# A change to a kernel

A Trainium2 kernel in raw Bass. Each change is traced through the code before it is run; then its result is given, and at the end why.

## The inputs

From the reference program:

~~~python
D_MODEL = 1024
BATCH = 1
SEQ = 256
DEPTH = 1
LRU_W = 256
LRU_BLOCKS = 4
LRU_BLOCK_W = LRU_W // LRU_BLOCKS
LRU_C = 8.0
CONV_W = 4
MLSTM_HEADS = 4
MLSTM_HEAD_DIM = 64
MLSTM_W = MLSTM_HEADS * MLSTM_HEAD_DIM
MLSTM_CHUNK = 64
SB_HEADS = 4
SB_HEAD_DIM = 64
SB_W = SB_HEADS * SB_HEAD_DIM
SB_BLOCK = 128
FF = ((8 * D_MODEL // 3 + 255) // 256) * 256
EPS = 1e-6
SPLIT_SIZES = (LRU_W, LRU_W, 2 * MLSTM_W, MLSTM_W, MLSTM_W, MLSTM_HEADS, MLSTM_HEADS,
               SB_W, SB_W, SB_W, D_MODEL, D_MODEL, D_MODEL)
IN_COLS = sum(SPLIT_SIZES)
MIX_WIDTH = D_MODEL
HEAD_DIM = 64
A_WIDTH = D_MODEL // 4
B_WIDTH = D_MODEL // 2
C_WIDTH = D_MODEL // 4
A_HEADS = A_WIDTH // HEAD_DIM
B_HEADS = B_WIDTH // HEAD_DIM
C_GROUPS = C_WIDTH // HEAD_DIM
IN_COLS_2 = 2 * A_WIDTH + 3 * B_WIDTH + 2 * C_WIDTH
CHUNK = 128
MOBA_BLOCK = 256
MOBA_TOPK = 3
Q_BLK = 64
CONV_WIDTH = 31
MEM_LEN = 256
X_HEADS = 4
X_HEAD_DIM = D_MODEL // X_HEADS
D_FF = 4 * D_MODEL
def setup_inputs(seed=0):
    out = dict(first_inputs(seed))
    for name, value in second_inputs(seed + 1).items():
        if name != "x":
            out[name + "_2"] = value
    return out
def setup_inputs(seed=0):
    import zlib
    import numpy as np
    out = dict(_drawn_inputs(seed))
    spreads = {}
    factors = {'norm_mix_g': 3.277,
     'lru_ba': 8.0,
     'lru_bx': 8.0,
     'mlstm_ig_b': 8.0,
     'norm_ffn_g': 3.388,
     'gate_ln_g_2': 3.015,
     'gate_ln_b_2': 7.552,
     'b_s_2': 5.675,
     'b_dw_2': 2.877,
     'conv_gn_b_2': 5.012}
    for name, (base, spread) in spreads.items():
        noise = np.random.default_rng([zlib.crc32(name.encode()), seed]).standard_normal(out[name].shape)
        drawn = base * np.exp(spread * noise) if base else spread * noise
        out[name] = __import__('jax').numpy.asarray(drawn.astype(out[name].dtype))
    for name, factor in factors.items():
        out[name] = (out[name] * factor).astype(out[name].dtype)
    return out
~~~

## The kernel

This version passes the check below. Parts that the changes do not touch are left out, as marked.

~~~python
from contextlib import ExitStack
import math
import concourse.bass as bass
from concourse import mybir
P = 128
T = 256
TT = T // P
D = 1024
KD = D // P
F1 = 2816
F2 = 4096
NB = 512
EPS = 1e-6
RAW = 3
SPLIT = 3
ARENA = 17466
LEAD = 2
GROUP = 2048
WARM = 12, 14, 14
DIAG = 3 * P
F32 = mybir.dt.float32
F32R = mybir.dt.float32r
ALU = mybir.AluOpType
ACT = mybir.ActivationFunctionType
AX = mybir.AxisListType
VEC_A = [("norm_mix_g", 8), ("norm_ffn_g", 8), ("pre_mix_g_2", 8), ("mem_g_2", 8), ("pre_x_g_2", 8),
         ("pre_ffn_g_2", 8), ("lru_ba", 2), ("lru_bx", 2), ("lru_lambda", 2), ("conv_lru_w", 8),
         ("conv_mlstm_w", 16), ("b_dw_2", 2), ("conv_gn_g_2", 2), ("conv_gn_b_2", 2), ("b_s_2", 4)]
VEC_OFF = {}
# ... lines 30 to 33 left out
VEC_ROWS = _n
DW_TAPS = 31
DW_ROWS = 2 * DW_TAPS
# ... lines 37 to 64 left out
    def add_kv(c):
        add(("kv", c), w["w_xkv_2"], 0, KD, [(0, c * NB, NB)], NB)
# ... lines 67 to 85 left out
class Semaphores:
    def __init__(self, new):
# ... lines 88 to 114 left out
        self.hid_t = new("hid_t")
        self.ident = new("ident")
        self.if_rows = new("if_rows")
        self.if_turned = new("if_turned")
# ... lines 119 to 163 left out
        self.post_sum = new("post_sum")
# ... lines 165 to 187 left out
        self.w_used = new("w_used")
# ... lines 189 to 214 left out
def two_blocks(nc, w, out):
# ... lines 216 to 218 left out
    with ctx:
        def sb(name, shape, dt=F32):
            return ctx.enter_context(nc.sbuf_tensor(name, shape, dt))
        def flat(ap):
            return ap.rearrange("p a b -> p (a b)")
# ... lines 224 to 239 left out
        dw = sb("dw", [P, DW_ROWS])
        ident = sb("ident", [P, P])
        block_mean = sb("block_mean", [P, P])
        if_bias = sb("if_bias", [4, 2])
# ... lines 244 to 264 left out
        SHARE = top[0]
# ... lines 266 to 272 left out
        MEM = top[0]
# ... lines 274 to 326 left out
        bank = [ctx.enter_context(nc.psum_tensor(f"bank{i}", [P, NB], F32)) for i in range(8)]
        sem = Semaphores(lambda name: ctx.enter_context(nc.semaphore(name)))
        raw_in = [ctx.enter_context(nc.semaphore(f"raw_in{s}")) for s in range(RAW)]
        def arrived(g):
            return 16 * sum(len(groups[i][0]) for i in range(g % RAW, g + 1, RAW))
        def by_pool(g):
            return g % 2 == 1 and g != 1
        def low_sem(g):
            return sem.low_by_pool if by_pool(g) else sem.low_by_dve
        def before(g):
            return sum(by_pool(i) == by_pool(g) for i in range(g + 1))
        def part(tiles, g):
            _, view, nk, width = groups[g]
            return tiles[g % len(tiles)][:, :].rearrange("p (k n) -> p k n", n=view)[:, 0:nk, 0:width]
        def split_of(kt, is_mem):
            if is_mem:
                return hid_h[kt // 4][:, kt % 4, :], hid_l[kt // 4][:, kt % 4, :]
            return act_h[:, kt, :], act_l[:, kt, :]
        def branch_of(b):
            return (hid1_h[b], hid1_l[b]) if b < 2 else (act_h[:, 4:6, :], act_l[:, 4:6, :])
        def hidden_of(c, first_ffn):
            return (hid1_h[c % 2], hid1_l[c % 2]) if first_ffn else (hid_h[c % 2], hid_l[c % 2])
        def col(name, i=0):
            return vec[:, VEC_OFF[name] + i:VEC_OFF[name] + i + 1]
        def f32(ap):
            return ap.bitcast(F32)
        def in2(ap):
            return ap.rearrange("p (a b) -> p a b", a=2)
        NORM_GAIN = ["norm_mix_g", "norm_ffn_g", "pre_mix_g_2", "mem_g_2", "pre_x_g_2", "pre_ffn_g_2"]
        X_READY_END = 4 + 4 + 2 + 3 * TT
        FINAL, POST = 6, 7
# ... lines 358 to 360 left out
            def __init__(self):
                self.steps, self.counts, self.used, self.pairs = 0, {}, 0, 0
            def seen(self, name, n=1):
                self.counts[name] = self.counts.get(name, 0) + n
                return self.counts[name]
            def step(self):
                self.steps += 1
                return self.steps
            def pair(self, back=0):
                i = 2 * ((self.pairs - 1 - back) % 2)
                return bank[i], bank[i + 1]
            def groups_of(self, key, mode):
                for g, kts in chunks[key]:
                    yield g, kts
                    self.used += 1
                self.pairs += {"W": 2, "F": 0}.get(mode, 1)
# ... lines 377 to 406 left out
        def _(pool):
# ... lines 408 to 430 left out
            def setup():
                pool.memset(ident[:, :], 0.0).then_inc(sem.pool_step, 1)
                pool.wait_ge(sem.pool_step, me.step())
                pool.affine_select(out=ident[:, :], in_=ident[:, :], compare_op=ALU.not_equal, fill=1.0, base=0,
                                   pattern=[[-1, P]], channel_multiplier=1).then_inc(sem.ident, 1)
                pool.memset(neg_half[:, :], -0.5).then_inc(sem.pool_step, 1)
                pool.wait_ge(sem.pool_step, me.step())
# ... lines 438 to 455 left out
            def norm(n):
                for t in range(TT):
                    pool.wait_ge(sem.sumsq, me.seen("sumsq", {FINAL: 2, 1: 3 - 2 * t}.get(n, 1)))
                    rsqrt(n, t, n in (FINAL, 1))
            def mlstm_cols():
                pool.wait_ge(sem.m_e, me.seen("m_e", 8))
                for a in (0, 2 * P):
                    part_e = m_e[:, :, a:a + P]
                    pool.affine_select(out=part_e, in_=part_e, compare_op=ALU.is_ge, fill=0.0, base=0,
                                       pattern=[[0, 4], [1, P]], channel_multiplier=-1).then_inc(sem.m_e_masked, 1)
            def strict(done, masked):
                pool.wait_ge(done, 4)
                for a in (0, 2 * P):
                    part_a = sb_a[:, :, a:a + P]
                    pool.affine_select(out=part_a, in_=part_a, compare_op=ALU.is_gt, fill=0.0, base=0,
                                       pattern=[[0, 4], [1, P]], channel_multiplier=-1).then_inc(masked, 1)
# ... lines 472 to 485 left out
            def ln_rstd():
                pool.wait_ge(sem.ln_stat, me.seen("ln_stat", 2))
                v = tiny[:, 17:20:2]
                pool.tensor_scalar(v, v, EPS, None, ALU.add).then_inc(sem.pool_step, 1)
                pool.wait_ge(sem.pool_step, me.step())
                pool.tensor_tensor(rstd[:, 24:26], v, neg_half[:, 0:2], ALU.pow).then_inc(sem.ln_rstd, 1)
            def merge_1():
                for c in range(2):
                    for t in range(TT):
                        pool.wait_ge(sem.merge, 4 + 2 * c + t + 1)
                        m = xn[:, t, c * NB:(c + 1) * NB]
                        pool.tensor_tensor(m, m, share_1[2 * c + t], ALU.add).then_inc(sem.merged_1, 1)
            def post_norm(i):
                for t in range(TT):
                    pool.wait_ge(sem.post_sum, me.seen("post_sum", 2 if i == 2 else 3 - 2 * t))
                    rsqrt(POST + i, t, True)
            def ahead_of(key, mode, hold=False):
                for g, _ in me.groups_of(key, mode):
                    if not (hold and g == chunks[key][-1][0]):
                        split_low(g + LEAD + 1)
# ... lines 506 to 576 left out
            def f(dst, src, func, **k):
                return act.activation(dst, src, func, **k)
            def split_high(upto):
                while split[0] < min(upto, n_groups):
                    g = split[0]
                    split[0] += 1
                    act.wait_ge(raw_in[g % RAW], arrived(g))
                    if g >= SPLIT:
                        act.wait_ge(sem.w_used, g - SPLIT + 1)
                    f(part(high, g), part(raw, g), ACT.Copy).then_inc(sem.w_high, 1)
            def setup():
                act.dma_start(x[:, 0, :], w["x"][0:P, :]).then_inc(sem.x_in, 16)
            def load_row(name):
                act.dma_start(row_g[:, :], w[name].partition_broadcast(P)).then_inc(sem.row_in, 16)
            def gain_0():
                act.wait_ge(sem.gain_turned, 1)
                f(vec[:, 0:KD], bank[4][:, 0:KD], ACT.Copy).then_inc(sem.vec_out, 1)
                act.wait_ge(sem.vec_out, me.seen("vec_out"))
            def vectors():
                act.wait_ge(sem.vec_turned, me.seen("vec_turned", 2))
                f(vec[:, KD:VEC_ROWS], bank[4][:, KD:VEC_ROWS], ACT.Copy).then_inc(sem.vec_out, 1)
                f(dw[:, :], bank[4][:, P:P + DW_ROWS], ACT.Copy).then_inc(sem.vec_out, 1)
                act.wait_ge(sem.vec_out, me.seen("vec_out", 2))
                lam = vec[:, VEC_OFF["lru_lambda"]:VEC_OFF["lru_lambda"] + 2]
                f(tiny[:, 0:2], lam, ACT.Abs).then_inc(sem.act_step, 1)
                act.wait_ge(sem.act_step, me.step())
                f(tiny[:, 2:4], tiny[:, 0:2], ACT.Exp, scale=-1.0).then_inc(sem.lam_e, 1)
            def square(src, t, c, junk, done):
                f(junk, src, ACT.Square, scale=1 / math.sqrt(D), accum_out=sums[:, t, c:c + 1]).then_inc(done, 1)
# ... lines 606 to 648 left out
            def norm(n):
                norm_stat(n)
                norm_split(n)
# ... lines 652 to 659 left out
            def gate_in(c):
                if c >= 3:
                    act.wait_ge(sem.y_a, 1)
                copy_pair(gates[:, 0, c * NB:(c + 1) * NB], gates[:, 1, c * NB:(c + 1) * NB], sem.gate_in, 0.5, ACT.Tanh)
            def ifsv_in():
                act.wait_ge(sem.w_used, me.used)
                for t, b in enumerate(me.pair()):
                    f(if_tok[:, t, :], b[:, 0:8], ACT.Copy)
                    f(s_v[:, t, :], b[:, 8:264], ACT.Copy).then_inc(sem.ifsv_in, 1)
            def vo_in():
                act.wait_ge(sem.w_used, me.used)
                for t, b in enumerate(me.pair()):
                    f(m_v[:, t, :, 0:64], b[:, 0:T].rearrange("p (h d) -> p h d", h=4), ACT.Copy)
                    f(m_o[:, t, :], b[:, T:2 * T], ACT.Tanh, scale=0.5).then_inc(sem.vo_in, 1)
            def sqk_in():
                act.wait_ge(sem.w_used, me.used)
                b0, b1 = me.pair()
                f(flat(s_q), b0[:, :], ACT.Copy, scale=0.125).then_inc(sem.sqk_in, 1)
                f(flat(s_k), b1[:, :], ACT.Copy).then_inc(sem.sqk_in, 1)
# ... lines 679 to 702 left out
            def lru_scan():
                act.wait_ge(sem.lru_gelu, me.seen("lru_gelu"))
                f(xa, xa, ACT.Tanh, scale=SQRT_2_PI).then_inc(sem.lru_tg, 1)
# ... lines 706 to 715 left out
            def mlstm_qk():
                act.wait_ge(sem.m_conv, me.seen("m_conv", 4))
                f(m_x_used, m_qk, ACT.Tanh, scale=0.5).then_inc(sem.m_tanh, 1)
            def mlstm_turn():
                act.wait_ge(sem.m_turned, me.seen("m_turned"))
                f(flat(y[:, 2:4, :]), bank[4][:, :], ACT.Copy, scale=0.5).then_inc(sem.y_b, 1)
                act.dma_start(mem, w["mem_2"].rearrange("(t p) d -> p t d", p=P)).then_inc(sem.mem_in, 16)
# ... lines 723 to 732 left out
            def sb_sums():
                for h in range(4):
                    act.wait_ge(sem.sb_sum, me.seen("sb_sum"))
                    f(sb_a[:, h, :], bank[4 + h][:, 0:DIAG], ACT.Exp).then_inc(sem.sb_a, 1)
            def sb_out():
                act.wait_ge(sem.sb_o, me.seen("sb_o"))
                f(flat(y[:, 4:6, :]), bank[4][:, :], ACT.Copy).then_inc(sem.y_c, 1)
            def high_of_branch(b):
                act.wait_ge((sem.y_a, sem.y_b, sem.y_c)[b], 1)
                if b == 2:
                    act.wait_ge(sem.w_used, me.used)
                f(flat(branch_of(b)[0]), flat(y[:, 2 * b:2 * b + 2, :]), ACT.Copy).then_inc(sem.act_h, 1)
            def turn_merged(c):
                if c == 0:
                    act.wait_ge(sem.w_used, me.used)
                for q in (2 * c, 2 * c + 1):
                    act.wait_ge(sem.turned, me.seen("turned"))
                    f(flat(act_h[:, 2 * q:2 * q + 2, :]), bank[4 + q][:, :], ACT.Copy, scale=0.5)\
                        .then_inc(sem.act_h, 1)
            def hidden1(c):
                act.wait_ge(sem.w_used, me.used)
                b0, _ = me.pair()
                f(h_act, b0[:, :], ACT.Tanh, scale=0.5).then_inc(sem.hid_t, 1)
                act.wait_ge(sem.hid_a, me.seen("hid_a", 1))
                f(flat(hidden_of(c, True)[0]), h_val, ACT.Copy).then_inc(sem.hid_h, 1)
            def hidden2(c):
                act.wait_ge(sem.w_used, me.used)
                for b in range(2):
                    src = me.pair()[b]
                    f(h_act, src[:, :], ACT.Relu).then_inc(sem.hid_t, 1)
                    act.wait_ge(sem.hid_a, me.seen("hid_a", 1))
                    f(flat(hid_h[c % 2][:, 2 * b:2 * b + 2, :]), h_val, ACT.Copy).then_inc(sem.hid_h, 1)
            def za_in():
                copy_pair(zg[:, 0, :], zg[:, 1, :], sem.za_in, 1.0, ACT.Gelu)
            def spatial_w_out():
                act.wait_ge(sem.ws_turned, me.seen("ws_turned"))
                f(spatial_t, bank[7][:, :].rearrange("p (h t) -> p h t", h=4), ACT.Copy).then_inc(sem.ws_out, 1)
            def qk2_in(i):
                d = (q2, k2)[i]
                copy_pair(d[:, 0:2, :], d[:, 2:4, :], sem.qk2_in, (0.125, 1.0)[i])
            def kv_in(c):
                if c < 2:
                    copy_pair(k_mem[:, 4 * c:4 * c + 2, :], k_mem[:, 4 * c + 2:4 * c + 4, :], sem.kv_in)
                else:
                    a = (c - 2) * NB
                    copy_pair(v_mem[:, 0, a:a + NB], v_mem[:, 1, a:a + NB], sem.kv_in)
            def zc_in():
                act.wait_ge(sem.w_used, me.used)
                f(cs, me.pair()[1][:, :], ACT.Tanh, scale=0.5).then_inc(sem.zc_t, 1)
            def high_of_bank(q, b, done):
                act.wait_ge(done, me.seen(done.name))
                f(flat(act_h[:, 2 * q:2 * q + 2, :]), b[:, :], ACT.Copy).then_inc(sem.act_h, 1)
# ... lines 785 to 792 left out
            def moba_turned():
                for h in range(4):
                    act.wait_ge(sem.mo_turned, me.seen("mo_turned"))
                    f(pt[:, h, :], bank[4 + h][:, 0:DIAG], ACT.Copy).then_inc(sem.mo_t, 1)
            def group_sd():
                act.wait_ge(sem.gn_var, me.seen("gn_var"))
                f(cs, bank[7][:, :], ACT.Sqrt, bias=EPS).then_inc(sem.gn_sd, 1)
            def group_tanh():
                act.wait_ge(sem.gn_z, me.seen("gn_z", 2))
                f(cs, cx, ACT.Tanh, scale=0.5).then_inc(sem.gn_t, 1)
            def group_norm_high():
                act.wait_ge(sem.gn_y, me.seen("gn_y"))
                f(flat(act_h[:, 6:8, :]), cx, ACT.Copy, scale=0.5).then_inc(sem.act_h, 1)
            def post_in(c):
                for t, b in enumerate(me.pair()):
                    if c == 1 and t == 0:
                        act.wait_ge(sem.tile0_used, me.seen("tile0_used"))
                    else:
                        act.wait_ge(sem.w_used, me.used)
                    square(b[:, :], t, c, post_junk[:, t, c * NB:(c + 1) * NB], sem.post_sum)
# ... lines 813 to 820 left out
            def xq_in(c):
                copy_pair(x_q[:, 4 * c:4 * c + 2, :], x_q[:, 4 * c + 2:4 * c + 4, :], sem.xq_in, 1 / 16)
# ... lines 823 to 830 left out
            def x_turned(i):
                for h in (2 * i, 2 * i + 1):
                    act.wait_ge(sem.x_turned, me.seen("x_turned"))
                    f(flat(x_pt[:, h, :, :]), bank[4 + h][:, :], ACT.Copy).then_inc(sem.x_t, 1)
            def x_out(i):
                act.wait_ge(sem.w_used, me.used)
                for q in (2 * i, 2 * i + 1):
                    act.wait_ge(sem.x_o, me.seen("x_o"))
                    f(flat(act_h[:, 2 * q:2 * q + 2, :]), bank[4 + q][:, :], ACT.Copy).then_inc(sem.act_h, 1)
            def ahead_of(key, mode, hold=False):
                for g, _ in me.groups_of(key, mode):
                    if not (hold and g == chunks[key][-1][0]):
                        split_high(g + LEAD + 1)
            def ahead_of_half(key, i):
                split_high(chunks[key][i][0] + LEAD + 1)
                me.used += 1
                me.pairs += i
# ... lines 848 to 974 left out
        def _(dve):
# ... lines 976 to 978 left out
            MUL, ADD, SUB, MAX, MIN = ALU.mult, ALU.add, ALU.subtract, ALU.max, ALU.min
# ... lines 980 to 989 left out
            def setup():
                dve.memset(lru_x[:, :, 0:3], 0.0)
                dve.memset(m_x[:, :, 0:3], 0.0)
                dve.memset(m_v[:, :, :, 64:65], 1.0)
                dve.memset(ones4[0:4], 1.0).then_inc(sem.dve_step, 1)
                dve.wait_ge(sem.dve_step, me.step())
            def vectors():
                dve.wait_ge(sem.lam_e, me.seen("lam_e"))
                e, s_, p_, q_ = tiny[:, 2:4], tiny[:, 4:6], tiny[:, 6:8], tiny[:, 14:16]
                ts(s_, e, 2.0, None, ADD).then_inc(sem.dve_step, 1)
                dve.wait_ge(sem.dve_step, me.step())
                dve.reciprocal(s_, s_).then_inc(sem.dve_step, 1)
                dve.wait_ge(sem.dve_step, me.step())
                tt(s_, s_, e, MUL).then_inc(sem.dve_step, 1)
                dve.wait_ge(sem.dve_step, me.step())
                tt(p_, s_, s_, MUL).then_inc(sem.dve_step, 1)
                dve.wait_ge(sem.dve_step, me.step())
                ts(q_, p_, 1 / 15, None, MUL).then_inc(sem.dve_step, 1)
                dve.wait_ge(sem.dve_step, me.step())
                for k in (13, 11, 9, 7, 5, 3):
                    stt(q_, q_, 1 / k, p_, ADD, MUL).then_inc(sem.dve_step, 1)
                    dve.wait_ge(sem.dve_step, me.step())
                stt(q_, q_, 1.0, s_, ADD, MUL).then_inc(sem.dve_step, 1)
                dve.wait_ge(sem.dve_step, me.step())
                lam = vec[:, VEC_OFF["lru_lambda"]:VEC_OFF["lru_lambda"] + 2]
                ts(s_, lam, -1.0, 0.0, MUL, MAX).then_inc(sem.dve_step, 1)
                dve.wait_ge(sem.dve_step, me.step())
                stt(s_, q_, 2.0, s_, MUL, ADD).then_inc(sem.dve_step, 1)
                dve.wait_ge(sem.dve_step, me.step())
                ts(tiny[:, 12:14], s_, -2.0, None, MUL)
                k = VEC_OFF["lru_ba"]
                ts(tiny[:, 8:12], vec[:, k:k + 4], 0.5, None, MUL).then_inc(sem.lru_cols, 1)
            def norm_diag(n):
                for t in range(TT):
                    dve.wait_ge(sem.rstd, me.seen("rstd"))
                    ts(diag[:, t, :], ident[:, :], rstd[:, 2 * n + t:2 * n + t + 1], None, MUL).then_inc(sem.diag, 1)
            def norm_split(n):
                for q in range(4):
# ... lines 1028 to 1033 left out
            def norm(n):
                norm_diag(n)
                norm_split(n)
            def final_norm():
                dve.wait_ge(sem.row_in, me.seen("row_in", 16))
                for t in range(TT):
                    dve.wait_ge(sem.rstd, me.seen("rstd"))
                    k = 2 * FINAL + t
                    stt(x[:, t, :], x[:, t, :], rstd[:, k:k + 1], row_g[:, :], MUL, MUL).then_inc(sem.x_ready, 1)
# ... lines 1043 to 1056 left out
            def lru_conv():
                dve.wait_ge(sem.lru_in, me.seen("lru_in", 2))
                dve.wait_ge(sem.vec_out, 3)
                conv(xa, lru_x, range(4), lambda j, c: col("conv_lru_w", 2 * j + c), 2, 0, sem.lru_conv)
# ... lines 1061 to 1076 left out
            def mlstm_cols():
                dve.wait_ge(sem.cols_turned, me.seen("cols_turned"))
                dve.tensor_copy(cols.rearrange("p a b c -> p (a b c)"), bank[7][:, 0:16]).then_inc(sem.cols, 1)
            def mlstm_qk():
                dve.wait_ge(sem.qk_in, me.seen("qk_in", 2))
                conv(m_qk, m_x, range(4), lambda j, c: col("conv_mlstm_w", 4 * j + c), 4, 0, sem.m_conv,
                     lambda dst, c: dst[:, c // 2, c % 2, :])
                dve.wait_ge(sem.m_tanh, me.seen("m_tanh"))
                stt(m_qk, m_x_used, 1.0, m_qk, ADD, MUL).then_inc(sem.m_qk, 1)
            def mlstm_scores():
                dve.wait_ge(sem.m_e_masked, me.seen("m_e_masked", 2))
                for h in range(4):
                    dve.wait_ge(sem.m_s, me.seen("m_s"))
                    b = bank[(6, 7, 4, 5)[h]]
                    stt(m_e[:, h, :], b[:, 0:DIAG], 1 / 32, m_e[:, h, :], MUL, MUL).then_inc(sem.m_p, 1)
# ... lines 1092 to 1133 left out
            def sb_scores():
                dve.wait_ge(sem.sb_ln, me.seen("sb_ln"))
                for h in range(4):
                    stt(sb_a[:, h, :], bank[4 + h][:, 0:DIAG], 0.0, sb_a[:, h, :], MAX, ADD).then_inc(sem.sb_sp, 1)
            def low_of_branch(b):
                dve.wait_ge(sem.act_h, me.seen("act_h"))
                h_, l_ = branch_of(b)
                tt(flat(l_), flat(y[:, 2 * b:2 * b + 2, :]), f32(flat(h_)), SUB).then_inc(sem.act_hl, 1)
# ... lines 1142 to 1158 left out
            def low_of_bank(q, scale=1.0, b=None):
                dve.wait_ge(sem.act_h, me.seen("act_h"))
                stt(flat(act_l[:, 2 * q:2 * q + 2, :]), (b or bank[4 + q])[:, :], scale,
                    f32(flat(act_h[:, 2 * q:2 * q + 2, :])), MUL, SUB).then_inc(sem.act_hl, 1)
            def turn_merged(c):
                for q in (2 * c, 2 * c + 1):
                    low_of_bank(q, 0.5)
            def x_out():
                for q in range(4):
                    low_of_bank(q)
            def wait_tile(t, split):
                if split and t == 0:
                    dve.wait_ge(sem.tile0_used, me.seen("tile0_used"))
                else:
                    dve.wait_ge(sem.w_used, me.used)
            def add_x(c):
                for t, b in enumerate(me.pair()):
                    wait_tile(t, c == 1)
                    o = x[:, t, c * NB:(c + 1) * NB]
                    tt(o, b[:, :], o, ADD).then_inc(sem.x_ready, 1)
            def add_acc():
                for t in range(TT):
                    wait_tile(t, True)
                    for c in range(2):
                        o = x[:, t, c * NB:(c + 1) * NB]
                        tt(o, bank[4 + 2 * t + c][:, :], o, ADD).then_inc(sem.x_ready, 1)
# ... lines 1185 to 1202 left out
            def za_in():
                dve.wait_ge(sem.za_in, me.seen("za_in", 2))
                for t in range(TT):
                    k = 20 + 6 * t
                    dve.bn_stats(tiny[:, k:k + 6], zg[:, t, T:2 * T]).then_inc(sem.dve_step, 1)
                    dve.wait_ge(sem.dve_step, me.step())
                    dve.bn_aggr(tiny[:, 16 + 2 * t:18 + 2 * t], tiny[:, k:k + 6]).then_inc(sem.ln_stat, 1)
# ... lines 1210 to 1251 left out
            def zc_in():
                dve.memset(glu[:, :, 0:DW_TAPS - 1], 0.0).then_inc(sem.dve_step, 1)
                dve.wait_ge(sem.dve_step, me.step())
                dve.wait_ge(sem.zc_t, me.seen("zc_t"))
                stt(glu[:, :, DW_TAPS - 1:], in2(cs), 1.0, in2(me.pair()[0][:, :]), ADD, MUL).then_inc(sem.zc_in, 1)
                dve.wait_ge(sem.zc_in, me.seen("zc_in"))
            def conv_dw(first, end):
                conv(cv, glu, range(first, end), lambda j, c: dw[:, 2 * j + c:2 * j + c + 1], 2, 0)
            def conv_bias():
                for c in range(2):
                    ts(cv[:, c, :], cv[:, c, :], 0.5, col("b_dw_2", c), MUL, ADD).then_inc(sem.conv_done, 1)
                dve.wait_ge(sem.conv_done, me.seen("conv_done", 2))
            def group_mean():
                dve.wait_ge(sem.gn_mean, me.seen("gn_mean"))
                tt(cx, flat(cv), bank[6][:, :], SUB).then_inc(sem.dve_step, 1)
                dve.wait_ge(sem.dve_step, me.step())
                tt(cs, cx, cx, MUL).then_inc(sem.gn_sq, 1)
# ... lines 1269 to 1279 left out
            def group_norm_low():
                dve.wait_ge(sem.act_h, me.seen("act_h"))
                stt(flat(act_l[:, 6:8, :]), cx, 0.5, f32(flat(act_h[:, 6:8, :])), MUL, SUB).then_inc(sem.act_hl, 1)
            def gain(b, t, c):
                dve.wait_ge(sem.post_sum, me.seen("post_sum"))
                if c == 0 and t == 0:
                    dve.wait_ge(sem.row_in, me.seen("row_in", 16))
                cut = slice(c * NB, (c + 1) * NB)
                tt(xn[:, t, cut], b[:, :], row_g[:, cut], MUL).then_inc(sem.zg, 1)
            def add_normed(i, t):
                dve.wait_ge(sem.zg, me.seen("zg", {2: 2}.get(i, 3 - 2 * t)))
                dve.wait_ge(sem.rstd, me.seen("rstd"))
                k = 2 * (POST + i) + t
                stt(x[:, t, :], xn[:, t, :], rstd[:, k:k + 1], x[:, t, :], MUL, ADD).then_inc(sem.x_ready, 1)
            def post_first():
                for t, b in enumerate(me.pair()):
                    gain(b, t, 0)
            def post_last(i):
                for t, b in enumerate(me.pair()):
                    gain(b, t, 1)
                    add_normed(i, t)
            def post_acc(i):
                for t in range(TT):
                    for c in range(2):
                        gain(bank[4 + 2 * t + c], t, c)
                    add_normed(i, t)
            def x_max(i):
                for h in (2 * i, 2 * i + 1):
                    dve.wait_ge(sem.x_s, me.seen("x_s"))
                    dve.tensor_reduce(neg_max[:, 2 * h:2 * h + 2], in2(bank[4 + h][:, :]), AX.X, MAX, negate=True)\
                        .then_inc(sem.x_max, 1)
            def x_norm(i):
                for h in (2 * i, 2 * i + 1):
                    dve.wait_ge(sem.x_p, me.seen("x_p"))
                    dve.reciprocal(soft[:, 2 * h:2 * h + 2], soft[:, 2 * h:2 * h + 2]).then_inc(sem.dve_step, 1)
                    dve.wait_ge(sem.dve_step, me.step())
                    for t in range(TT):
                        ins = ts(x_p[:, h, t, :], x_p[:, h, t, :], soft[:, 2 * h + t:2 * h + t + 1], None, MUL)
                    ins.then_inc(sem.x_n, 1)
            def ahead_of(key, mode, hold=False):
                for g, _ in me.groups_of(key, mode):
                    if not (hold and g == chunks[key][-1][0]):
                        split_low(g + LEAD + 1)
            setup()
            norm_diag(0)
            split_low(1)
            norm_split(0)
            ahead_of("lru", "C")
            lru_conv()
            vectors()
            ahead_of("qk", "C")
            ahead_of("ifsv", "T")
            if_rows()
            ahead_of("vo", "T")
            ahead_of("sqk", "C")
            mlstm_cols()
            mlstm_qk()
            ahead_of(("gate", 0), "T")
            lru_scan()
            mlstm_scores()
            ahead_of(("gate", 1), "T")
            mlstm_out()
            ahead_of(("gate", 2), "T")
            sb_scores()
            ahead_of(("gate", 3), "T")
            for b in range(2):
                low_of_branch(b)
            ahead_of(("gate", 4), "T")
            norm(3)
            ahead_of(("gate", 5), "T")
            low_of_branch(2)
            for b in range(3):
                ahead_of(("branch", b), "W", hold=b == 2)
                merge(b)
            for c in range(2):
                turn_merged(c)
                ahead_of(("wo_top", c), "T")
            for c in range(2):
                ahead_of(("wo_bottom", c), "T")
                add_x(c)
            norm(1)
            n1 = F1 // 256
            for c in range(n1 + 1):
                if c < n1:
                    ahead_of(("up1", c), "C")
                    hidden1(c)
                if c >= 1:
                    ahead_of(("down1", c - 1), "F")
            add_acc()
            final_norm()
            norm_diag(2)
            ahead_of(("kv", 0), "C")
            norm_split(2)
            ahead_of("zc", "C")
            zc_in()
            ahead_of("q2", "C")
            conv_dw(0, 8)
            ahead_of("k2", "C")
            conv_dw(8, 17)
            ahead_of("za", "T")
            moba_scores(0)
            conv_dw(17, 20)
            moba_norm(0)
            ahead_of("v2", "T")
            conv_dw(20, 24)
            za_in()
            moba_scores(1)
            ln_apply()
            conv_dw(24, 28)
            ahead_of(("kv", 1), "C")
            conv_dw(28, DW_TAPS)
            conv_bias()
            moba_norm(1)
            ahead_of(("kv", 2), "T")
            low_of_bank(1, b=bank[4])
            group_mean()
            spatial()
            ahead_of(("kv", 3), "T")
            low_of_bank(0, b=bank[5])
            low_of_bank(2, b=bank[4])
            for c in range(2):
                ahead_of(("mix_top", c), "T")
            group_norm()
            group_norm_low()
            ahead_of(("mix_bottom", 0), "T")
            post_first()
            ahead_of(("mix_bottom", 1), "T", hold=True)
            post_last(0)
            norm_diag(4)
            split_low(me.used + LEAD)
            norm_split(4)
            for c in range(2):
                ahead_of(("xq", c), "C")
            for i in range(2):
                x_max(i)
                x_norm(i)
            x_out()
            ahead_of(("xo", 0), "T")
            post_first()
            ahead_of(("xo", 1), "T", hold=True)
            post_last(1)
            norm_diag(5)
            split_low(me.used + LEAD)
            norm_split(5)
            n2 = F2 // NB
            for c in range(n2 + 1):
                if c < n2:
                    ahead_of(("up2", c), "C")
                    hidden2(c)
                if c >= 1:
                    ahead_of(("down2", c - 1), "F")
            post_acc(2)
        @block.tensor
        def _(pe):
            me = Count()
            def mm(dst, lhs, rhs, start=True, stop=True, loose=True):
                return pe.matmul(dst, lhs, rhs, start=start, stop=stop, skip_group_check=loose)
            def mm3(dst, lhs_h, lhs_l, rhs_h, rhs_l, start, stop):
                mm(dst, lhs_l, rhs_h, start, False)
                mm(dst, lhs_h, rhs_l, False, False)
                return mm(dst, lhs_h, rhs_h, False, stop)
            def products(key, mode, c=0, width=NB, fresh=False, tile0=False, first=True, last=True, kt0=0, is_mem=False,
                         between=None):
                parity = me.pairs % 2
                ids = chunks[key]
                n_kt = sum(len(kts) for _, kts in ids)
                for g, kts in me.groups_of(key, mode):
                    if between and kts[0]:
                        between()
                    pe.wait_ge(low_sem(g), before(g))
                    wh, wl = part(high, g), part(low, g)
                    by_tile = tile0 and kts[-1] == n_kt - 1
                    order = [(j, kt, t) for j, kt in enumerate(kts) for t in range(TT)]
                    if by_tile:
                        order = [(j, kt, t) for t in range(TT) for j, kt in enumerate(kts)]
                    for j, kt, t in order:
                        s0, s1 = kt == 0 and first, kt == n_kt - 1 and last
                        tok = slice(t * P, (t + 1) * P)
                        if fresh and t == 0 and kt % 2 == 0:
                            pe.wait_ge(sem.act_hl, me.seen("act_hl"))
                        if mode == "F":
                            in_h, in_l = (half[:, kt, :] for half in hidden_of(c, key[0] == "down1"))
                        else:
                            in_h, in_l = split_of(kt0 + kt, is_mem)
                        if mode == "T":
                            ins = mm3(bank[2 * parity + t][:, 0:width], in_h[:, tok], in_l[:, tok],
                                      wh[:, j, 0:width], wl[:, j, 0:width], s0, s1)
                        elif mode == "C":
                            for i in (2 * t, 2 * t + 1):
                                ch = slice(i * P, (i + 1) * P)
                                o = (i % 2) * T
                                ins = mm3(bank[2 * parity + i // 2][:, o:o + T], wh[:, j, ch], wl[:, j, ch],
                                          in_h, in_l, s0 and o == 0, s1)
                        else:
                            for n in range(2):
                                ins = mm3(bank[4 + 2 * t + n][:, :], in_h[:, tok], in_l[:, tok],
                                          wh[:, j, n * NB:(n + 1) * NB], wl[:, j, n * NB:(n + 1) * NB], s0, s1)
                        if by_tile and t == 0 and s1:
                            ins.then_inc(sem.tile0_used, 1)
                    ins.then_inc(sem.w_used, 1)
            def branch_products(b):
                parity = me.pairs % 2
                for g, kts in me.groups_of(("branch", b), "W"):
                    pe.wait_ge(low_sem(g), before(g))
                    wh, wl = part(high, g), part(low, g)
                    for n in range(2):
                        if b:
                            pe.wait_ge(sem.merge, 4 * (b - 1) + 2 * n + 2)
                        elif n:
                            pe.wait_ge(sem.gate_in, 12)
                        cut = slice(n * NB, (n + 1) * NB)
                        for t in range(TT):
                            tok = slice(t * P, (t + 1) * P)
                            for kt in kts:
                                in_h, in_l = branch_of(b)
                                ins = mm3(bank[2 * ((parity + n) % 2) + t][:, :], in_h[:, kt, tok], in_l[:, kt, tok],
                                          wh[:, kt, cut], wl[:, kt, cut], kt == 0, kt == kts[-1])
                        ins.then_inc((sem.half_used, sem.w_used)[n], 1)
            def turn(dst, src):
                n = src.shape[0]
                return pe.transpose(dst, src, ident[0:n, 0:n])
            def keep_warm(n):
                for i in range(n):
                    mm(bank[5][:, 0:P], ident[:, :], ident[:, :])
            def gain_0():
                pe.wait_ge(sem.ident, me.seen("ident"))
                pe.wait_ge(sem.gain_in, 16)
                turn(bank[4][:, 0:KD], vec_rows[0:KD, :]).then_inc(sem.gain_turned, 1)
                keep_warm(WARM[0])
                pe.wait_ge(sem.vec_out, me.seen("vec_out"))
            def vectors():
                pe.wait_ge(sem.vec_in, 16 * (len(VEC_A) - 1))
                turn(bank[4][:, 0:VEC_ROWS], vec_rows[0:VEC_ROWS, :]).then_inc(sem.vec_turned, 1)
                pe.wait_ge(sem.dw_in, me.seen("dw_in", 16))
                turn(bank[4][:, P:P + DW_ROWS], dw_rows[0:DW_ROWS, :]).then_inc(sem.vec_turned, 1)
            def turn_merged(c):
                pe.wait_ge(sem.merged, 2 * c + 2)
                pe.wait_ge(sem.y_c, 1)
                for q in (2 * c, 2 * c + 1):
                    for k in range(2):
                        for t in range(TT):
                            kt = 2 * q + k
                            ins = turn(bank[4 + q][:, k * T + t * P:k * T + (t + 1) * P], xn[:, t, kt * P:(kt + 1) * P])
                    ins.then_inc(sem.turned, 1)
            def norm(src=x):
                for t in range(TT):
                    pe.wait_ge(sem.diag, me.seen("diag"))
                    for kt in range(KD):
                        o = (kt % 2) * T + t * P
                        ins = mm(bank[4 + kt // 2][:, o:o + P], src[:, t, kt * P:(kt + 1) * P], diag[:, t, :])
                        if t == 1 and kt % 2:
                            ins.then_inc(sem.turned, 1)
            def if_rows():
                pe.wait_ge(sem.ifsv_in, 2)
                for k in range(2):
                    for t in range(TT):
                        ins = turn(bank[6][0:4, k * T + t * P:k * T + (t + 1) * P], if_tok[:, t, 4 * k:4 * k + 4])
                ins.then_inc(sem.if_turned, 1)
            def lru_gates():
                pe.wait_ge(sem.lru_conv, me.seen("lru_conv", 2))
                pe.wait_ge(sem.gate_w, me.seen("gate_w", 16 * 8))
                for i in range(2):
                    for c in range(2):
                        ins = mm(bank[4 + i][:, c * T:(c + 1) * T], gate_w[i][:, c, :], xa[:, c, :])
                ins.then_inc(sem.lru_z, 1)
            def mlstm_cols():
                pe.wait_ge(sem.exp_m, me.seen("exp_m"))
                for k, r in enumerate((1, 5)):
                    for t in range(TT):
                        o = 8 * k + 4 * t
                        ins = turn(bank[7][:, o:o + 4], rows[0:4, r, t * P:(t + 1) * P])
                ins.then_inc(sem.cols_turned, 1)
                pe.wait_ge(sem.consts, me.seen("consts", 5))
                pe.wait_ge(sem.lru_t, 2)
                for h in range(4):
                    ins = mm(bank[4 + h // 2][:, (h % 2) * T:(h % 2 + 1) * T], head_row[0:4, h, :], rows[0:4, 4, :])
                    if h % 2:
                        ins.then_inc(sem.m_bc, 1)
            def scores(dst, q, k, h):
                p_ = slice(64 * (h % 2), 64 * (h % 2) + 64)
                mm(dst[:, 0:T], k[p_, h // 2, 0:P], q[p_, h // 2, :])
                return mm(dst[:, T:DIAG], k[p_, h // 2, P:T], q[p_, h // 2, P:T], start=False)
            def mlstm_scores():
                pe.wait_ge(sem.m_qk, me.seen("m_qk"))
                pe.wait_ge(sem.m_e, me.seen("m_e", 8))
                pe.wait_ge(sem.cols, me.seen("cols"))
                for h in range(4):
                    scores(bank[(6, 7, 4, 5)[h]], m_qk[:, 0], m_qk[:, 1], h).then_inc(sem.m_s, 1)
            def mlstm_out():
                pe.wait_ge(sem.m_p, me.seen("m_p", 4))
                pe.wait_ge(sem.vo_in, 2)
                for h in range(4):
                    o = slice(65 * h, 65 * h + 65)
                    mm(bank[6][:, o], m_e[:, h, 0:P], m_v[:, 0, h, :], start=h == 0)
                    mm(bank[7][:, o], m_e[:, h, P:T], m_v[:, 0, h, :], start=h == 0, stop=False)
                    ins = mm(bank[7][:, o], m_e[:, h, T:DIAG], m_v[:, 1, h, :], start=False)
                ins.then_inc(sem.m_y, 1)
            def turn_256(dst, src):
                for c in range(2):
                    for t in range(TT):
                        ins = turn(dst[:, c * T + t * P:c * T + (t + 1) * P], src[:, t, c * P:(c + 1) * P])
                return ins
            def mlstm_turn():
                pe.wait_ge(sem.m_yb, me.seen("m_yb", 2))
                turn_256(bank[4], m_tmp).then_inc(sem.m_turned, 1)
            def sb_scores():
                pe.wait_ge(sem.sqk_in, 2)
                for h in (1, 2, 3, 0):
                    if h == 0:
                        pe.wait_ge(sem.y_b, me.seen("y_b"))
                    scores(bank[4 + h], s_q, s_k, h).then_inc(sem.sb_z, 1)
            def sb_sums():
                pe.wait_ge(sem.sb_masked, me.seen("sb_masked", 2))
                pe.wait_ge(sem.sb_sp, me.seen("sb_sp", 4))
                for h in range(4):
                    b, a = bank[4 + h], sb_a[:, h, :]
                    scores(b, s_q, s_k, h)
                    mm(b[:, 0:T], neg_tri, a[:, 0:T], start=False)
                    mm(b[:, P:T], neg_one, a[:, T:DIAG], start=False)
                    mm(b[:, T:DIAG], neg_tri, a[:, T:DIAG], start=False).then_inc(sem.sb_sum, 1)
            def weighted(dst, v, p, h, hh, start):
                q = slice(64 * (h % 2), 64 * (h % 2) + 64)
                d = slice(64 * h, 64 * h + 64)
                mm(dst[q, 0:T], v[:, 0, d], p[:, hh, 0:T], start=start, stop=False)
                return mm(dst[q, P:T], v[:, 1, d], p[:, hh, T:DIAG], start=False)
            def sb_out():
                pe.wait_ge(sem.sb_a_masked, me.seen("sb_a_masked", 2))
                pe.wait_ge(sem.sb_a, me.seen("sb_a", 4))
                for h in (0, 1, 2, 3):
                    ins = weighted(bank[4][:, (h // 2) * T:(h // 2 + 1) * T], s_v, sb_a, h, h, h < 2)
                ins.then_inc(sem.sb_o, 1)
            def spatial_w_turn():
                pe.wait_ge(sem.ws_masked, me.seen("ws_masked"))
                for h in range(4):
                    ins = turn(bank[7][:, h * P:(h + 1) * P], spatial_w[:, h, :])
                ins.then_inc(sem.ws_turned, 1)
            def moba_scores(i):
                if i == 1:
                    pe.wait_ge(sem.mo_sc, me.seen("mo_sc", 4))
                for h in range(4 * i, 4 * i + 4):
                    if h == 3:
                        pe.wait_ge(sem.ws_out, me.seen("ws_out"))
                    q = slice(64 * (h % 2), 64 * (h % 2) + 64)
                    b = bank[4 + h % 4]
                    mm(b[:, 0:P], q2[q, h // 2, 0:P], k2[q, h // 2, 0:P])
                    mm(b[:, P:DIAG], q2[q, h // 2, P:T], k2[q, h // 2, :], start=False).then_inc(sem.mo_s, 1)
            def moba_turn(i):
                if i == 0:
                    pe.wait_ge(sem.mo_sc, me.seen("mo_sc", 4))
                else:
                    pe.wait_ge(sem.act_hl, me.seen("act_hl"))
                    pe.wait_ge(sem.ya2_tok, me.seen("ya2_tok", 2))
                    pe.wait_ge(sem.gn_sq, me.seen("gn_sq"))
                for h in range(4):
                    pe.wait_ge(sem.mo_n, me.seen("mo_n"))
                    for k in range(3):
                        ins = turn(bank[4 + h][:, k * P:(k + 1) * P], sc[:, 4 * i + h, k * P:(k + 1) * P])
                    ins.then_inc(sem.mo_turned, 1)
            def moba_values(i):
                for h in range(4):
                    ins = weighted(bank[4][:, (h // 2) * T:(h // 2 + 1) * T], v2, pt, 4 * i + h, h, h < 2)
                ins.then_inc(sem.mo_o, 1)
            def spatial():
                pe.wait_ge(sem.vn, me.seen("vn", 2))
                for t in range(TT):
                    for h in range(4):
                        o = t * T + h * 64
                        ins = mm(bank[5][:, o:o + 64], spatial_t[:, h, :], vn[:, t, h * 64:h * 64 + 64])
                ins.then_inc(sem.mixed, 1)
            def group_mean():
                pe.wait_ge(sem.conv_done, me.seen("conv_done", 2))
                mm(bank[6][:, :], block_mean[:, :], flat(cv)).then_inc(sem.gn_mean, 1)
            def group_var():
                mm(bank[7][:, :], block_mean[:, :], cs).then_inc(sem.gn_var, 1)
            def x_scores(i):
                for h in (2 * i, 2 * i + 1):
                    pe.wait_ge(sem.xq_in, 2 + 2 * (h // 2))
                    for t in range(TT):
                        for k in range(2):
                            ins = mm(bank[4 + h][:, t * T:(t + 1) * T], x_q[:, 2 * h + k, t * P:(t + 1) * P],
                                     k_mem[:, 2 * h + k, :], start=k == 0, stop=k == 1)
                    ins.then_inc(sem.x_s, 1)
            def x_turn(i):
                for h in (2 * i, 2 * i + 1):
                    pe.wait_ge(sem.x_n, me.seen("x_n"))
                    for m in range(2):
                        for t in range(TT):
                            ins = turn(bank[4 + h][:, m * T + t * P:m * T + (t + 1) * P],
                                       x_p[:, h, t, m * P:(m + 1) * P])
                    ins.then_inc(sem.x_turned, 1)
            def x_out(i):
                pe.wait_ge(sem.x_t, me.seen("x_t", 2))
                for h in (2 * i, 2 * i + 1):
                    for c in range(2):
                        for m in range(2):
                            ch = slice((2 * h + c) * P, (2 * h + c + 1) * P)
                            ins = mm(bank[4 + h][:, c * T:(c + 1) * T], v_mem[:, m, ch], x_pt[:, h, m, :],
                                     start=m == 0, stop=m == 1)
                    ins.then_inc(sem.x_o, 1)
            gain_0()
            norm()
            products("lru", "C", fresh=True)
            vectors()
            products("qk", "C")
            pe.wait_ge(sem.lru_in, 2)
            products("ifsv", "T", width=264)
            if_rows()
            pe.wait_ge(sem.qk_in, 2)
            products("vo", "T")
            lru_gates()
            pe.wait_ge(sem.ifsv_in, 2)
            products("sqk", "C")
            mlstm_cols()
            pe.wait_ge(sem.vo_in, 2)
            products(("gate", 0), "T")
            mlstm_scores()
            pe.wait_ge(sem.sqk_in, 2)
            products(("gate", 1), "T")
            mlstm_out()
            pe.wait_ge(sem.gate_in, 2)
            products(("gate", 2), "T")
            mlstm_turn()
            sb_scores()
            pe.wait_ge(sem.gate_in, 4)
            products(("gate", 3), "T")
            sb_sums()
            pe.wait_ge(sem.gate_in, 6)
            products(("gate", 4), "T")
            pe.wait_ge(sem.sb_a, 4)
            norm(mem)
            pe.wait_ge(sem.act_hl, me.seen("act_hl", 3))
            sb_out()
            pe.wait_ge(sem.gate_in, 8)
            products(("gate", 5), "T")
            for b in range(3):
                if b == 2:
                    pe.wait_ge(sem.act_hl, me.seen("act_hl", 4))
                branch_products(b)
            for c in range(2):
                turn_merged(c)
                pe.wait_ge(sem.merge, 10 + 2 * c)
                products(("wo_top", c), "T", fresh=c == 0, last=False)
            for c in range(2):
                products(("wo_bottom", c), "T", kt0=4, fresh=c == 0, tile0=c == 1, first=False)
            norm()
            n1 = F1 // 256
            for c in range(n1 + 1):
                if c < n1:
                    if c >= 2:
                        pe.wait_ge(sem.hid_a, c - 1)
                    products(("up1", c), "C", fresh=c == 0)
                if c >= 1:
                    pe.wait_ge(sem.hid_hl, c)
                    products(("down1", c - 1), "F", c - 1, tile0=c == n1, first=c == 1, last=c == n1)
            products(("kv", 0), "C", is_mem=True)
            norm()
            products("zc", "C", fresh=True)
            pe.wait_ge(sem.kv_in, 2)
            products("q2", "C")
            pe.wait_ge(sem.zc_in, 1)
            products("k2", "C")
            spatial_w_turn()
            pe.wait_ge(sem.qk2_in, 3)
            moba_scores(0)
            products("za", "T")
            pe.wait_ge(sem.qk2_in, 4)
            moba_scores(1)
            products("v2", "T")
            moba_turn(0)
            pe.wait_ge(sem.za_in, 2)
            products(("kv", 1), "C", is_mem=True)
            pe.wait_ge(sem.v2_in, 2)
            pe.wait_ge(sem.mo_t, me.seen("mo_t", 4))
            moba_values(0)
            spatial()
            group_mean()
            products(("kv", 2), "T", is_mem=True)
            moba_turn(1)
            pe.wait_ge(sem.kv_in, 4)
            products(("kv", 3), "T", is_mem=True)
            pe.wait_ge(sem.mo_t, me.seen("mo_t", 4))
            turn_256(bank[5], vn).then_inc(sem.ya2_turned, 1)
            group_var()
            moba_values(1)
            pe.wait_ge(sem.act_hl, me.seen("act_hl"))
            pe.wait_ge(sem.kv_in, 6)
            products(("mix_top", 0), "T", last=False)
            pe.wait_ge(sem.kv_in, 8)
            products(("mix_top", 1), "T", last=False)
            for c in range(2):
                products(("mix_bottom", c), "T", kt0=4, fresh=c == 0, tile0=c == 1, first=False)
            keep_warm(WARM[1])
            norm()
            products(("xq", 0), "C", fresh=True)
            products(("xq", 1), "C", between=lambda: x_scores(0))
            x_turn(0)
            x_scores(1)
            x_out(0)
            x_turn(1)
            x_out(1)
            for c in range(2):
                products(("xo", c), "T", fresh=c == 0, tile0=c == 1)
            keep_warm(WARM[2])
            norm()
            n2 = F2 // NB
            for c in range(n2 + 1):
                if c < n2:
                    if c >= 2:
                        pe.wait_ge(sem.hid_a, F1 // 256 + 2 * (c - 1))
                    products(("up2", c), "C", fresh=c == 0)
                if c >= 1:
                    pe.wait_ge(sem.hid_hl, F1 // 256 + 2 * c)
                    products(("down2", c - 1), "F", c - 1, tile0=c == n2, first=c == 1, last=c == n2)
_INS = ["x", "norm_mix_g", "w_in", "conv_lru_w", "lru_wa", "lru_ba", "lru_wx", "lru_bx", "lru_lambda",
        "conv_mlstm_w", "mlstm_ig_b", "mlstm_fg_b", "w_out_lru", "w_out_mlstm", "w_out_sb", "w_o", "norm_ffn_g",
        "w_ffn_in", "w_ffn_out", "final_norm_g", "mem_2", "pre_mix_g_2", "w_in_2", "gate_ln_g_2", "gate_ln_b_2",
        "w_s_2", "b_s_2", "w_dw_2", "b_dw_2", "conv_gn_g_2", "conv_gn_b_2", "w_out_2", "post_mix_g_2", "pre_x_g_2",
        "mem_g_2", "w_xq_2", "w_xkv_2", "w_xo_2", "post_x_g_2", "pre_ffn_g_2", "w_ff1_2", "w_ff2_2", "post_ffn_g_2"]
_FLAT = {name for name, _ in VEC_A} | {"w_dw_2"}
def kernel(**inputs):
    import numpy as _np
    import concourse.bacc as _bacc
    from concourse.bass_utils import run_bass_kernel_spmd as _run
    nc = _bacc.Bacc("TRN2", target_bir_lowering=False, num_devices=1)
    arrays, args = {}, {}
    for name in _INS:
        a = _np.ascontiguousarray(inputs[name])
        if a.ndim > 1 and a.shape[0] == 1:
            a = a[0]
        if name in _FLAT:
            a = a.reshape(-1)
        arrays[f"in_{name}_dram"] = a
        args[name] = nc.dram_tensor(f"in_{name}_dram", a.shape, mybir.dt.from_np(a.dtype), kind="ExternalInput").ap()
    out = nc.dram_tensor("out_0_dram", (T, D), F32, kind="ExternalOutput").ap()
    two_blocks(nc, args, out)
    r = _run(nc, [arrays], core_ids=[0])
    return r.results[0]["out_0_dram"].reshape(1, T, D)
~~~

## The check

Each version is built for the chip and then run in the instruction-level simulator with its race detector on. The run must end, and the outputs must be finite and agree with the reference within bounds. A version can fail by a data race, a semaphore race, a deadlock, NaN or inf, wrong values, a read of memory that it has not written, or a refusal by the build. The simulator fills memory that was never written with NaN and refuses most reads of bytes that still belong to an earlier tile.

## Change 1, to the kernel above

~~~diff
--- before.py
+++ after.py
@@ -1498,9 +1498,9 @@
             def turn(dst, src):
                 n = src.shape[0]
                 return pe.transpose(dst, src, ident[0:n, 0:n])
-            def keep_warm(n):
+            def keep_warm(n, spare=5):
                 for i in range(n):
-                    mm(bank[5][:, 0:P], ident[:, :], ident[:, :])
+                    mm(bank[spare][:, 0:P], ident[:, :], ident[:, :])
             def gain_0():
                 pe.wait_ge(sem.ident, me.seen("ident"))
                 pe.wait_ge(sem.gain_in, 16)
@@ -1678,6 +1678,7 @@
                     ins.then_inc(sem.x_o, 1)
             gain_0()
             norm()
+            keep_warm(WARM[0], 0)
             products("lru", "C", fresh=True)
             vectors()
             products("qk", "C")
~~~

### Trace

1. Hunk 1 gives `keep_warm` a parameter `spare=5` and changes its destination from `bank[5][:, 0:P]` to `bank[spare][:, 0:P]`. Hunk 2 adds `keep_warm(WARM[0], 0)` on the tensor queue, between the first `norm()` and `products("lru", "C", fresh=True)`. It touches PSUM bank 0, columns 0:128, all partitions, and reads `ident`. No semaphore, shape or count is changed.

2. Old callers: `keep_warm(WARM[0])` in `gain_0`, `keep_warm(WARM[1])` and `keep_warm(WARM[2])` pass only n. They get spare = 5 and emit the same instructions as before. Hunk 1 alone is neutral.

3. New instructions: WARM[0] is 12, so twelve matmuls are issued with `ident[:, :]` as both operands. Contraction is 128, output is 128 by 128 fp32, 512 bytes per partition, inside one 2 KiB bank. Both operands are fp32 SBUF and the destination is fp32 PSUM, which is legal for the tensor engine. `mm` defaults give start=True, stop=True and the loose group check.

4. Is `ident` complete? Pool does the memset, waits on `sem.pool_step`, then runs `affine_select` with `.then_inc(sem.ident, 1)`. The tensor queue executes `pe.wait_ge(sem.ident, me.seen("ident"))` at value 1 in `gain_0`, ahead of all twelve. The printed code has no later write to `ident`; `norm_diag` only reads it, and for this SBUF tensor reads beside reads are harmless here.

5. Could the junk land in a bank still holding something? The first `norm()` writes `bank[4 + kt // 2]` for kt 0..7, so banks 4 to 7. Its results are read from there by the splits on the scalar and vector engines, some perhaps while the new matmuls run. Bank 0 is a different bank, so those reads neither lose data nor collide. The default 5 would have hit a live bank; the added call passes 0.

6. Does another engine access bank 0 at this time? `Count.pairs` starts at 0 and only `groups_of` changes it; `gain_0` and `norm` never call it. So "lru" is the first user of pair 0 (banks 0 and 1). Its consumer line is in `copy_pair`, which is left out; printed siblings such as `ifsv_in` wait on `sem.w_used` at `me.used`. Early reads outside the products include `gain_0` and `vectors` on bank 4, and the splits of step 5 on banks 4 to 7. Nothing printed reads bank 0 before the lru products.

7. Does the junk enter the lru sums? In `products`, parity = 0. At kt = 0, t = 0, i = 0: o = 0, destination `bank[0][:, 0:256]`, start is `s0 and o == 0`, true. The first matmul of `mm3` carries it, clearing the written bits over the whole bank on all four quadrants and overwriting 0:256, including the junk columns 0:128. At i = 1: o = 256, start False, bits clear, so the first of the three overwrites 256:512. At t = 1 the destination is bank 1, untouched by the change.

8. Middle and last trips: at kt = 3 and kt = 7 start is False everywhere and both halves add to their own sums. No warm matmul stands between these, because the call sits wholly before the first group.

9. Ordering of the write pair in bank 0: the last warm matmul and the first lru matmul run on one queue. The Trainium skill's TensorE page states that matmuls start and complete in program order. Both use the full array from row 0, so the different-row-tile hazard does not arise. A reader released by a later `ins.then_inc(sem.w_used, 1)` therefore sees the warm writes finished too.

10. Neighbours and counts: the preceding `norm` matmuls keep their `sem.turned` increments on themselves. The following `pe.wait_ge(sem.act_hl, me.seen("act_hl"))` and the low-part wait keep their thresholds. The twelve matmuls wait on nothing, so no cycle can form; they only delay the queue briefly. Products of 0 and 1 are finite.

11. Can the later parity reuse be disturbed? `pairs` and `used` are unchanged by `keep_warm`, so "qk" still takes banks 2 and 3 and "ifsv" takes 0 and 1 after `pe.wait_ge(sem.lru_in, 2)`.

12. Weighing: no fault was found. The riskiest new access is the warm write to `bank[0][:, 0:P]` directly before the lru accumulation; it is closed by `s0 and o == 0` on the first lru matmul in that bank, together with in-order matmul completion. The forecast is that the version passes.

Verdict before the run: it passes the check (chance of passing: 96 in 100).

### Result

The version passed the check.

## Why change 1 passed

A near version failed with a data race:

~~~text
PsumBankConflict: PSUM bank conflict (core 0): PE WRITE(bank3) and the earlier Activation READ(bank3) both use PSUM bank 3, partitions 0-31, and nothing orders them: the earlier instruction is Activation instruction #281 and engine PE is only synchronized with Activation instructions through #278.
Prior Instruction I-1260 : ACT Activation wait:S[w_used]>=83 out=[dt.float32@arena_set+6144:[[17466, 128], [1, 512]], dt.float32@sums_set+2:[[4, 128], [1, 1]]] in=[dt.float32@bank3_set:[[512, 128], [1, 512]], 0, 0.03125, 0] func=ActivationFunctionType.Square  update:S[post_sum]++1
[cut]
~~~

From that version to this one:

~~~diff
--- before.py
+++ after.py
@@ -1499,7 +1499,7 @@
                 n = src.shape[0]
                 return pe.transpose(dst, src, ident[0:n, 0:n])
-            def keep_warm(n):
+            def keep_warm(n, spare=5):
                 for i in range(n):
-                    mm(bank[3][:, 0:P], ident[:, :], ident[:, :])
+                    mm(bank[spare][:, 0:P], ident[:, :], ident[:, :])
             def gain_0():
                 pe.wait_ge(sem.ident, me.seen("ident"))
@@ -1679,5 +1679,5 @@
             gain_0()
             norm()
-            keep_warm(WARM[0])
+            keep_warm(WARM[0], 0)
             products("lru", "C", fresh=True)
             vectors()
~~~

The added call could most easily have broken by writing a bank that still had a reader, or by leaving junk in the lru sums. `keep_warm(WARM[0], 0)` writes bank 0. The first `norm()` uses `bank[4 + kt // 2]`, and no printed line reads bank 0 that early. In "lru", parity is 0, and `s0 and o == 0` starts the bank on its first product, so the junk is overwritten. TensorE matmuls complete in program order (skill page), so the two writes to bank 0 are ordered.

In the near version every warm matmul went to `bank[3]`. The message names a PE write to bank 3 against a `Square` that waits for `w_used>=83`. Its output `sums_set+2` is t = 1, c = 0, so it is `post_in(0)`. That read is released by the first half's products, while PE goes on to the second half in banks 0 and 1 and then to a late warm call, likely `keep_warm(WARM[1])`, with no wait on `post_sum`.

Here the late calls keep `spare=5`. Before `WARM[1]`, the `act_hl` waits cover `low_of_bank(0, b=bank[5])`. Before `WARM[2]`, the four `fresh` waits of "xo" cover `x_out`'s reads of bank 5. The DVE reads in turn wait for `act_h`, which covers the scalar reads. The checker's rule: two engines on one bank and one 32-partition quadrant need an order.

The trace in hindsight. The forecast was right. Steps 5 to 7 and 9 decided it: bank 0 has no early reader, the first lru product restarts the bank, and matmuls complete in order. One statement is false: step 6 says that only `groups_of` changes `pairs`, but the scalar engine's `ahead_of_half` also runs `me.pairs += i`. The tensor queue has no such call, so its parity for "lru" is still 0 and the conclusion stands. Step 2 says only that the old callers emit the same instructions; it does not trace the `act_hl` waits that free bank 5 before the two late calls, which is where the near version's fault lay. Steps 5 and 6 leaned on the left-out `norm_split` and `copy_pair`. The pass shows that the simulator found no conflict on bank 0 and no wrong sum on this version; nothing was run on a chip.

To carry over. When filler matmuls are added or their bank is changed, check for every call site that the last reader of that bank is ordered before the call on the tensor queue, and that the next group in it begins with a start.
